# A change to a kernel

A Trainium2 kernel in Tile. Each change is traced through the code before it is run; then its result is given, and at the end why.

## The inputs

From the reference program:

~~~python
D_MODEL = 2048
BATCH = 1
SEQ = 256
DEPTH = 1
CHUNK = 64
N_MIXERS = 2
EPS = 1e-6
GLA_HEADS = 4
GLA_KEY_WIDTH = D_MODEL // 2
GLA_VAL_WIDTH = D_MODEL
GLA_DK = GLA_KEY_WIDTH // GLA_HEADS
GLA_DV = GLA_VAL_WIDTH // GLA_HEADS
GLA_GATE_RANK = 16
GLA_GATE_TEMP = 16.0
GLA_IN_WIDTH = 2 * GLA_KEY_WIDTH + 2 * GLA_VAL_WIDTH + GLA_GATE_RANK
S5_WIDTH = D_MODEL // 2
S5_GROUP = 16
S5_GROUPS = S5_WIDTH // S5_GROUP
S5_STATE = 64
S5_DT_MIN = 1e-3
S5_DT_MAX = 1e-1
S5_EIG_CLIP = -1e-4
MLP_HIDDEN = 4 * D_MODEL
kernel_name = "hybrid_gla_s5_stream_block"
~~~

The reference program's inputs, by name, type and shape:

~~~text
x: float32 [1, 256, 2048]
gla_norm: float32 [1, 2048]
gla_w_in: float32 [1, 2048, 6160]
gla_w_gate_up: float32 [1, 16, 1024]
gla_b_gate: float32 [1, 1024]
gla_o_norm: float32 [1, 512]
gla_w_out: float32 [1, 2048, 2048]
s5_norm: float32 [0, 2048]
s5_w_in: float32 [0, 2048, 1024]
s5_lam_re: float32 [0, 64, 64]
s5_lam_im: float32 [0, 64, 64]
s5_log_dt: float32 [0, 64]
s5_b_re: float32 [0, 64, 64, 16]
s5_b_im: float32 [0, 64, 64, 16]
s5_c_re: float32 [0, 64, 16, 64]
s5_c_im: float32 [0, 64, 16, 64]
s5_d: float32 [0, 1024]
s5_w_out: float32 [0, 1024, 4096]
mlp_norm: float32 [1, 2048]
mlp_w_up: float32 [1, 2048, 8192]
mlp_w_down: float32 [1, 8192, 2048]
final_norm: float32 [2048]
~~~

## The kernel

This version passes the check below.

~~~python
from collections import deque
from contextlib import ExitStack
import concourse.bass as bass
import concourse.tile as tile
from concourse import mybir
from concourse._compat import with_exitstack
from concourse.masks import make_identity
F32 = mybir.dt.float32
F32R = mybir.dt.float32r
AF = mybir.ActivationFunctionType
ALU = mybir.AluOpType
P = 128
T = 256
NT = T // P
D = 2048
KT = D // P
HEADS = 4
DK = 256
DV = 512
KEYW = HEADS * DK
RANK = 16
CHUNK = 64
GATE_TEMP = 16.0
HID = 8192
EPS = 1e-6
G = 1024
GT = 512
WMAX = G + RANK
SLOT = 1088
OFF = 48
ROUNDS = HID // D
WARM = 9
FINE = 3
@with_exitstack
def tile_gla_mlp(ctx, tc, x, xt, cols, w_vg, w_in, w_gate, w_out, w_up, w_down, final_norm, out):
    nc = tc.nc
    const = ctx.enter_context(tc.tile_pool(name="const", bufs=1))
    big = ctx.enter_context(tc.tile_pool(name="big", bufs=2))
    mid = ctx.enter_context(tc.tile_pool(name="mid", bufs=1))
    wpool = ctx.enter_context(tc.tile_pool(name="wpool", bufs=4))
    tmp = ctx.enter_context(tc.tile_pool(name="tmp", bufs=2))
    st = ctx.enter_context(tc.tile_pool(name="st", bufs=4))
    acc_p = ctx.enter_context(tc.tile_pool(name="acc_p", bufs=6, space=bass.MemoryType.PSUM))
    aux_p = ctx.enter_context(tc.tile_pool(name="aux_p", bufs=2, space=bass.MemoryType.PSUM))
    def acc_banks(n):
        return [acc_p.tile([P, 512], F32, tag="acc", name="acc") for _ in range(n)]
    def aux_bank():
        return aux_p.tile([P, 512], F32, tag="aux", name="aux")
    side = deque()
    def pump(n=1):
        with tc.issue_after(last_hi[0].ins), tc.issue_after(last_lo[0].ins):
            for _ in range(n):
                if side:
                    side.popleft()()
    def flush():
        while side:
            side.popleft()()
    last_load, last_hi, last_lo = [None], [None], [None]
    def slots(off=0):
        return [wpool.tile([P, SLOT], F32R, tag=i, name=i)[:, off:] for i in ("hi", "lo")]
    def parts(raw, n, to, pieces=None):
        hi, lo = to
        for s in (slice(*p) for p in pieces or [(0, n)]):
            last_hi[0] = nc.scalar.copy(hi[:, s], raw[:, s])
            last_lo[0] = nc.vector.tensor_tensor(lo[:, s], raw[:, s], hi[:, s].bitcast(F32), op=ALU.subtract)
        return hi, lo
    def weights(src, n, pieces=None, room=None, skip=0, keep=False, off=0):
        to = room or slots(off)
        raw = wpool.tile([P, WMAX], F32, tag="raw", name="raw", bufs=5)
        for s in (slice(*p) for p in pieces or [(0, n)]):
            dst = raw[:, s]
            if len(src.shape) == 3:
                dst = dst.rearrange("p (i c) -> p i c", i=2)
                last_load[0] = nc.sync.dma_start(out=dst, in_=src)
            else:
                last_load[0] = nc.sync.dma_start(out=dst, in_=src[:, s])
        both = parts(raw, n, to, pieces or [(skip, n)])
        return (raw, both) if keep else both
    def halves(o, x, w, first, last):
        n = w.shape[-1]
        for c in range(0, n, T) if n % T == 0 else (0,):
            m = slice(c, c + T) if n % T == 0 else slice(0, n)
            nc.tensor.matmul(o[:, m], x, w[:, m], start=first and c == 0, stop=last, skip_group_check=True)
    def natural(ah, al, source, n, cuts, pumps=1, ahead=None, even=(0, 8)):
        acc = acc_banks(NT * len(cuts))
        acc = [acc[t * len(cuts) : (t + 1) * len(cuts)] for t in range(NT)]
        for kt in range(KT):
            wh, wl = weights(source(kt), n, ahead and ahead(kt), off=0 if kt in even else 16)
            for t in range(NT):
                sh, sl = (a[:, kt, t * P : (t + 1) * P] for a in (ah, al))
                for i, (s, w) in enumerate(((sh, wh), (sh, wl), (sl, wh))):
                    for c, (lo, hi) in enumerate(cuts):
                        halves(acc[t][c], s, w[:, lo:hi], kt == 0 and i == 0, kt == KT - 1 and i == 2)
            if kt < KT - 1:
                pump(pumps)
        return acc
    def turned(ah, al, w, c0, even=(0, 4)):
        acc = acc_banks(GT // P // 2)
        for kp in range(KT // 2):
            wh, wl = weights(w[2 * kp * P : 2 * (kp + 1) * P, c0 : c0 + GT].rearrange("(i p) c -> p i c", p=P), 2 * GT, off=0 if kp in even else OFF)
            for i in range(2):
                kt = 2 * kp + i
                for j in range(GT // P):
                    s = slice(i * GT + j * P, i * GT + (j + 1) * P)
                    o = acc[j // 2][:, j % 2 * T : (j % 2 + 1) * T]
                    for n, (u, m) in enumerate(((wh, ah), (wh, al), (wl, ah))):
                        nc.tensor.matmul(
                            o, u[:, s], m[:, kt], start=kt == 0 and n == 0 and j % 2 == 0,
                            stop=kt == KT - 1 and n == 2, skip_group_check=True,
                        )
                if kt < KT - 1:
                    pump()
        return acc
    HALF = [(0, 512), (512, 1024)]
    def rows(w, c0, n=G, r0=0):
        return lambda kt: w[r0 + kt * P : r0 + (kt + 1) * P, c0 : c0 + n]
    colt = const.tile([P, 44], F32, name="colt")
    nc.scalar.dma_start(out=colt, in_=cols)
    g1 = lambda kt: colt[:, kt : kt + 1]
    g2 = lambda kt: colt[:, KT + kt : KT + kt + 1]
    go = lambda i: colt[:, 2 * KT + i : 2 * KT + i + 1]
    bg = lambda i: colt[:, 2 * KT + 4 + i : 2 * KT + 5 + i]
    ones = const.tile([P, P], F32, name="ones")
    nc.vector.memset(ones, 1.0)
    warm = aux_bank()
    for _ in range(WARM):
        nc.tensor.matmul(warm[:, :P], ones, ones, start=True, stop=True)
    one = const.tile([P, 1], F32, name="one")
    nc.scalar.copy(one, ones[:, :1])
    ident = const.tile([P, P], F32, name="ident")
    make_identity(nc, ident)
    mhalf = const.tile([P, 1], F32, name="mhalf")
    nc.gpsimd.memset(mhalf, -0.5)
    kab = big.tile([P, 2, 8, T], F32, tag="C", name="kab")
    zz = big.tile([P, 2, 8, T], F32, tag="C", name="zz")
    xth, xtl = (big.tile([P, KT, T], F32R, tag="A" + i, name="x" + i, bufs=1) for i in "hl")
    xv = xt.rearrange("(kt p) t -> p kt t", p=P)
    xr = zz.rearrange("p a b t -> p (a b) t")
    cuts = [(0, 264), (264, 528), (528, WMAX)]
    x_done = [0]
    x_loads = {0: 1, 1: 2, 2: 3, 3: 4, 4: 6, 5: 8, 6: 12, 8: KT}
    def input_tile(kt):
        if kt in x_loads:
            s = slice(0 if kt == 0 else x_done[0], x_loads[kt])
            nc.sync.dma_start(out=xr[:, s, :], in_=xv[:, s, :])
            x_done[0] = x_loads[kt]
        nc.scalar.activation(xth[:, kt, :], xr[:, kt, :], AF.Copy, scale=g1(kt))
        nc.vector.scalar_tensor_tensor(
            xtl[:, kt, :], xr[:, kt, :], g1(kt), xth[:, kt, :].bitcast(F32), op0=ALU.mult, op1=ALU.subtract
        )
        return cuts if kt == 0 else [(0, 528), (528, WMAX)] if kt < FINE else None
    h = const.tile([P, NT, D], F32, name="h")
    GR = 64 + RANK
    wgu = mid.tile([GR, KEYW], F32, tag="db", name="wgu")
    wgs = mid.tile([GR, KEYW], F32R, tag="qt", name="wgs")
    r1 = const.tile([P, NT], F32, name="r1")
    r1k = const.tile([P, NT], F32, name="r1k")
    def clear_gate():
        nc.gpsimd.memset(wgu, 0.0)
        nc.gpsimd.memset(gn, 0.0)
    def load_h(t, half):
        c = slice(half * G, (half + 1) * G)
        with tc.issue_after(last_load[0].ins):
            nc.sync.dma_start(out=h[:, t, c], in_=x[t * P : (t + 1) * P, c])
    def load_gate():
        for p in (0, 32, 64):
            nc.scalar.dma_start(out=wgu[p : p + RANK, :], in_=w_gate)
    ms1 = st.tile([P, NT], F32, name="ms1")
    def rsqrt(dst, ms):
        nc.gpsimd.tensor_tensor(dst, ms, mhalf, op=ALU.pow)
    def token_ssq(t):
        nc.scalar.activation(
            kab[:, 0].rearrange("p b c -> p (b c)"), h[:, t, :], AF.Square,
            accum_out=ms1[:, t : t + 1],
        )
    def token_rsqrt():
        nc.vector.tensor_scalar(ms1, ms1, 1.0 / D, EPS, op0=ALU.mult, op1=ALU.add)
        for t in range(NT):
            rsqrt(r1[:, t : t + 1], ms1[:, t : t + 1])
        nc.vector.tensor_scalar(r1k, r1, DK ** -0.5, None, op0=ALU.mult)
    def split_gate():
        nc.scalar.copy(wgs, wgu)
        nc.vector.tensor_tensor(wgs[64:GR, :], wgu[64:GR, :], wgs[64:GR, :].bitcast(F32), op=ALU.subtract)
    nothing = lambda: None
    side.extend([clear_gate] + [nothing] * 4 + [load_gate] + [nothing] * 2 + [split_gate])
    side.extend([lambda t=t, c=c: load_h(t, c) for t in range(NT) for c in range(2)])
    side.extend([lambda: token_ssq(0), lambda: (token_ssq(1), token_rsqrt())])
    vh = big.tile([P, NT, D], F32R, tag="B", name="vh")
    vl = big.tile([P, NT, D], F32R, tag="B", name="vl")
    gn = const.tile([P, NT, GR], F32, name="gn")
    def put_v(bank, n, t, c0):
        nc.scalar.activation(vh[:, t, c0 : c0 + n], bank[:, :n], AF.Copy, scale=r1[:, t : t + 1])
        nc.vector.scalar_tensor_tensor(
            vl[:, t, c0 : c0 + n], bank[:, :n], r1[:, t : t + 1],
            vh[:, t, c0 : c0 + n].bitcast(F32), op0=ALU.mult, op1=ALU.subtract,
        )
    acc = natural(xth, xtl, rows(w_vg, 0, WMAX), WMAX, cuts, ahead=input_tile)
    flush()
    for t in range(NT):
        put_v(acc[t][0], 264, t, 0)
        put_v(acc[t][1], 264, t, 264)
        put_v(acc[t][2], 496, t, 528)
        for p in (0, 32, 64):
            nc.scalar.activation(gn[:, t, p : p + RANK], acc[t][2][:, 496:512], AF.Copy, scale=r1[:, t : t + 1])
    gt = const.tile([GR, T], F32R, name="gt")
    db = None
    dq = const.tile([P, 8, 2], F32, name="dq")
    z0, z1 = (zz[:, i].rearrange("p a t -> p (a t)") for i in range(2))
    z1v = zz[:, 1].rearrange("p a (b s) -> p a b s", b=2)
    z0v = zz[:, 0].rearrange("p a (b s) -> p a b s", b=2)
    z0c = zz[:, 0].rearrange("p a (b s) -> p a b s", b=4)
    def turn_gate():
        b = aux_bank()
        for t in range(NT):
            nc.tensor.transpose(b[:GR, t * P : (t + 1) * P], gn[:, t, :], ident)
        nc.scalar.copy(gt, b[:GR, :T])
        m = slice(32, 32 + RANK)
        nc.vector.tensor_tensor(gt[m, :], b[m, :T], gt[m, :].bitcast(F32), op=ALU.subtract)
    def gate_logits(i):
        b = aux_bank()
        for j in range(2):
            c = 2 * i + j
            nc.tensor.matmul(b[:, j * T : (j + 1) * T], wgs[:, c * P : (c + 1) * P], gt, start=True, stop=True)
        for j in range(2):
            c = 2 * i + j
            o = slice(c * T, (c + 1) * T)
            s = b[:, j * T : (j + 1) * T]
            nc.scalar.activation(z0[:, o], s, AF.Abs, bias=bg(c))
            nc.vector.tensor_scalar(z1[:, o], s, bg(c), 0.0, op0=ALU.add, op1=ALU.min)
    def part(i):
        return slice(i * KEYW, (i + 1) * KEYW), slice(4 * i, 4 * i + 4)
    def gate_exp():
        nc.scalar.activation(z0, z0, AF.Exp, scale=-1.0)
    def gate_ln():
        nc.scalar.activation(z0, z0, AF.Ln, bias=1.0)
    def gate_log(i):
        o, _ = part(i)
        nc.vector.tensor_tensor(z1[:, o], z1[:, o], z0[:, o], op=ALU.subtract)
    def gate_scan(c):
        for lo, hi, before in ((0, P, 0.0), (T - CHUNK, T, 0.0), (P, T - CHUNK, zz[:, 0, c, T - 1 :])):
            nc.vector.tensor_tensor_scan(
                zz[:, 0, c, lo:hi], ones[:, : hi - lo], zz[:, 1, c, lo:hi], before, op0=ALU.mult, op1=ALU.add
            )
    def gate_spans(i):
        _, c = part(i)
        end = z0c[:, c, 1:3, CHUNK - 1 :].to_broadcast([P, 4, 2, P])
        nc.vector.tensor_tensor(z1v[:, c], end, z0v[:, c], op=ALU.subtract)
    def gate_spans_even():
        nonlocal db
        db = mid.tile([P, 8, 2, CHUNK], F32, tag="db", name="db")
        end = z0c[:, :, 0::3, CHUNK - 1 :].to_broadcast([P, 8, 2, CHUNK])
        nc.vector.tensor_tensor(db, end, z0c[:, :, 0::3, :], op=ALU.subtract)
    def gate_decays():
        nc.scalar.activation(z1, z1, AF.Exp, scale=1.0 / GATE_TEMP)
    def gate_decays_even():
        nc.scalar.activation(db, db, AF.Exp, scale=1.0 / GATE_TEMP)
        nc.scalar.activation(dq, z0v[:, :, 1, CHUNK - 1 :: CHUNK], AF.Exp, scale=1.0 / GATE_TEMP)
    gate = [turn_gate]
    gate += [lambda i=i: gate_logits(i) for i in range(4)]
    gate += [gate_exp, gate_ln]
    gate += [lambda i=i: gate_log(i) for i in range(2)]
    gate += [lambda c=c: gate_scan(c) for c in range(8)]
    gate += [lambda i=i: gate_spans(i) for i in range(2)]
    gate += [gate_spans_even, gate_decays, gate_decays_even]
    for g in gate:
        side.extend([g, nothing])
    def decay_k(c):
        kc = kab[:, 0, c].rearrange("p (b s) -> p b s", b=4)
        kb = kab[:, 1, c, :P].rearrange("p (b s) -> p b s", b=2)
        nc.vector.tensor_tensor(kb, kc[:, 0::3], db[:, c], op=ALU.mult)
        nc.vector.tensor_tensor(kab[:, 0, c], kab[:, 0, c], zz[:, 1, c], op=ALU.mult)
    for half in range(2):
        acc = turned(xth, xtl, w_in, KEYW + half * GT)
        for b in range(2):
            c0 = 4 * half + 2 * b
            nc.scalar.copy(kab[:, 0, c0 : c0 + 2], acc[b].rearrange("p (i t) -> p i t", i=2))
    side.extend([lambda c=c: decay_k(c) for c in range(8)])
    QW = T + 3 * CHUNK
    qt = mid.tile([P, 8, QW], F32, tag="qt", name="qt")
    def extend_q(c):
        nc.scalar.copy(qt[:, c, T : T + CHUNK], qt[:, c, CHUNK:P])
        nc.vector.tensor_tensor(
            qt[:, c, T + CHUNK :].rearrange("p (b s) -> p b s", b=2),
            qt[:, c, P:T].rearrange("p (b s) -> p b s", b=2),
            dq[:, c, :].unsqueeze(2).to_broadcast([P, 2, CHUNK]),
            op=ALU.mult,
        )
    for half in range(2):
        acc = turned(xth, xtl, w_in, half * GT)
        for b in range(2):
            c0 = 4 * half + 2 * b
            nc.scalar.copy(qt[:, c0 : c0 + 2, :T], acc[b].rearrange("p (i t) -> p i t", i=2))
        side.extend([lambda c=c: extend_q(c) for c in range(4 * half, 4 * half + 4)])
    ath = [None] * HEADS
    atl = [None] * HEADS
    def scores(hd):
        ba, bb = aux_bank(), aux_bank()
        c0 = 2 * hd
        def mm(o, k, q):
            for c in range(2):
                nc.tensor.matmul(o, kab[:, k[0], c0 + c, k[1] : k[1] + P], q(qt[:, c0 + c]), start=c == 0, stop=c == 1)
        mm(bb[:, P:T], (1, 0), lambda q: q[:, :T].rearrange("p (b s) -> p b s", b=4)[:, 0::3])
        mm(ba[:, CHUNK:T], (0, 0), lambda q: q[:, T:])
        mm(bb[:, :P], (0, P), lambda q: q[:, P:T])
        a_h = tmp.tile([P, 3 * P], F32R, tag="ath", name="ath", bufs=4)
        a_l = tmp.tile([P, 3 * P], F32R, tag="atl", name="atl", bufs=4)
        first, last = slice(0, CHUNK), slice(CHUNK, P)
        for t, parts, b, src, dst, n in (
            (0, slice(0, P), ba, CHUNK, CHUNK, 3 * CHUNK),
            (0, first, bb, P, 0, CHUNK),
            (1, slice(0, P), bb, 0, T, CHUNK),
            (1, last, bb, T - CHUNK, T + CHUNK, CHUNK),
        ):
            o = slice(dst, dst + n)
            nc.scalar.activation(a_h[parts, o], b[parts, src : src + n], AF.Copy, scale=r1[parts, t : t + 1])
            nc.vector.scalar_tensor_tensor(
                a_l[parts, o], b[parts, src : src + n], r1[parts, t : t + 1], a_h[parts, o].bitcast(F32),
                op0=ALU.mult, op1=ALU.subtract,
            )
        for a in (a_h, a_l):
            nc.gpsimd.memset(a[last, :CHUNK].bitcast(F32), 0.0)
            nc.gpsimd.memset(a[first, T + CHUNK :].bitcast(F32), 0.0)
        ath[hd], atl[hd] = a_h, a_l
    side.extend([lambda: None] + [lambda hd=hd: scores(hd) for hd in range(HEADS)])
    acc = natural(xth, xtl, rows(w_in, 3 * KEYW), G, HALF)
    flush()
    for t in range(NT):
        for c in range(2):
            put_v(acc[t][c], 512, t, G + 512 * c)
    on = big.tile([P, NT, D], F32, tag="C", name="on")
    def attend(hd, t):
        o = aux_bank()
        blocks = [(0, 0)] if t == 0 else [(0, P), (1, T)]
        vs = slice(hd * DV, (hd + 1) * DV)
        n = 0
        for src, lo in blocks:
            a_h, a_l = (a[hd][:, lo : lo + P] for a in (ath, atl))
            for s, v in ((a_h, vh), (a_h, vl), (a_l, vh)):
                nc.tensor.matmul(o, s, v[:, src, vs], start=n == 0, stop=n == 3 * len(blocks) - 1)
                n += 1
        ss = st.tile([P, 1], F32, tag="oss", name="oss")
        sq = tmp.tile([P, DV], F32, tag="t512", name="sq", bufs=3)
        nc.scalar.activation(sq, o, AF.Square, scale=r1k[:, t : t + 1], accum_out=ss)
        nc.vector.tensor_scalar(ss, ss, 1.0 / DV, EPS, op0=ALU.mult, op1=ALU.add)
        rs = st.tile([P, 1], F32, tag="ors", name="ors")
        rsqrt(rs, ss)
        nc.vector.tensor_scalar(on[:, t, vs], o, r1k[:, t : t + 1], rs, op0=ALU.mult, op1=ALU.mult)
    side.extend([lambda: None] + [lambda hd=hd, t=t: attend(hd, t) for hd in range(HEADS) for t in range(NT)])
    oth = otl = None
    def gate_out(acc, c0):
        for t in range(NT):
            for c in range(2):
                lo = c0 + 512 * c
                s = tmp.tile([P, 512], F32, tag="t512", name="sr", bufs=3)
                nc.scalar.activation(s, acc[t][c], AF.Silu, scale=r1[:, t : t + 1])
                nc.vector.tensor_tensor(on[:, t, lo : lo + 512], on[:, t, lo : lo + 512], s, op=ALU.mult)
    def turn(src, dh, dl, gain, q):
        b = aux_bank()
        for i in range(2):
            kt = 2 * q + i
            for t in range(NT):
                nc.tensor.transpose(b[:, i * T + t * P : i * T + (t + 1) * P], src[:, t, kt * P : (kt + 1) * P], ident)
        for i in range(2):
            kt = 2 * q + i
            s = b[:, i * T : (i + 1) * T]
            nc.scalar.activation(dh[:, kt, :], s, AF.Copy, scale=gain(kt))
            nc.vector.scalar_tensor_tensor(
                dl[:, kt, :], s, gain(kt), dh[:, kt, :].bitcast(F32), op0=ALU.mult, op1=ALU.subtract
            )
    acc = natural(xth, xtl, rows(w_in, 4 * KEYW), G, HALF)
    flush()
    gate_out(acc, 0)
    oth = big.tile([P, KT, T], F32R, tag="B", name="oth")
    otl = big.tile([P, KT, T], F32R, tag="B", name="otl")
    gain_o = lambda kt: go(kt % 4)
    side.extend([lambda: None] + [lambda q=q: turn(on, oth, otl, gain_o, q) for q in range(4)])
    acc = natural(xth, xtl, rows(w_in, 5 * KEYW), G, HALF)
    flush()
    gate_out(acc, G)
    side.extend([lambda q=q: turn(on, oth, otl, gain_o, q) for q in range(4, 8)])
    hs = const.tile([P, NT, 4], F32, name="hs")
    def add_h(acc, c0):
        for t in range(NT):
            for c in range(2):
                lo = c0 + 512 * c
                nc.vector.tensor_tensor(h[:, t, lo : lo + 512], acc[t][c], h[:, t, lo : lo + 512], op=ALU.add)
    def ssq_h(c0):
        for t in range(NT):
            for c in range(2):
                lo = c0 + 512 * c
                sq = tmp.tile([P, 512], F32, tag="t512", name="sq", bufs=3)
                nc.scalar.activation(sq, h[:, t, lo : lo + 512], AF.Square, accum_out=hs[:, t, lo // 512 : lo // 512 + 1])
    acc = natural(oth, otl, rows(w_out, 0), G, HALF)
    flush()
    add_h(acc, 0)
    hth, htl = (big.tile([P, KT, T], F32R, tag="A" + i, name="h" + i, bufs=1) for i in "hl")
    side.extend([lambda: None] + [lambda q=q: turn(h, hth, htl, g2, q) for q in range(4)])
    side.append(lambda: ssq_h(0))
    acc = natural(oth, otl, rows(w_out, G), G, HALF)
    flush()
    add_h(acc, G)
    side.extend([lambda q=q: turn(h, hth, htl, g2, q) for q in range(4, 8)])
    r2 = const.tile([P, NT], F32, name="r2")
    def scale2():
        ssq_h(G)
        ms2 = st.tile([P, NT], F32, name="ms2")
        nc.vector.reduce_sum(ms2, hs, axis=mybir.AxisListType.X)
        nc.vector.tensor_scalar(ms2, ms2, 1.0 / D, EPS, op0=ALU.mult, op1=ALU.add)
        for t in range(NT):
            rsqrt(r2[:, t : t + 1], ms2[:, t : t + 1])
    def scale2_row():
        b = aux_bank()
        for t in range(NT):
            d = tmp.tile([P, P], F32, tag="t512", name="diag", bufs=3)
            nc.vector.tensor_scalar(d, ident, r2[:, t : t + 1], None, op0=ALU.mult)
            nc.tensor.matmul(b[:, t * P : (t + 1) * P], ones, d, start=True, stop=True)
        nc.scalar.copy(r2row, b[:, :T])
    side.extend([scale2, nothing, scale2_row])
    A11, A12, A21, A22, S3, S1, S2, S4 = range(8)
    KP = KT // 2
    work = mid.tile([P, 3 * G + T], F32, tag="qt", name="work")
    r2row = work[:, 3 * G :]
    work = work[:, : 3 * G].rearrange("p (b c) -> p b c", b=3)
    ends = mid.tile([P, 4, T], F32, tag="db", name="ends")
    def up(r, q, act):
        acc = turned(hth, htl, w_up, r * D + q * GT, even=() if r else (0, 4) if q == 0 else (0,))
        flush()
        f = work[:, 2].rearrange("p (f s) -> p f s", f=8)
        for b in range(2):
            s = tmp.tile([P, 2, T], F32, tag="t512", name="su", bufs=3)
            nc.vector.scalar_tensor_tensor(
                s, acc[b].rearrange("p (i t) -> p i t", i=2), 0.0, r2row.unsqueeze(1).to_broadcast([P, 2, T]),
                op0=ALU.max, op1=ALU.mult,
            )
            nc.scalar.activation(
                f[:, :4].rearrange("p (t i) s -> p i t s", t=2), s.rearrange("p i (t s) -> p i t s", t=2), AF.Square
            )
            sub = lambda o, x, y: nc.vector.tensor_tensor(o, x, y, op=ALU.subtract)
            sub(f[:, S3 : S1 + 1], f[:, A21 : A21 + 1].to_broadcast([P, 2, P]), f[:, A11 : A22 + 1 : 3])
            sub(f[:, S2], f[:, A11], f[:, S1])
            sub(f[:, S4], f[:, A12], f[:, S2])
            oh, ol = (act[q][:, b, i].rearrange("p f s -> p (f s)") for i in range(2))
            nc.scalar.copy(oh, work[:, 2])
            nc.vector.tensor_tensor(ol, work[:, 2], oh.bitcast(F32), op=ALU.subtract)
    def stationary(act, kp, f):
        return [act[kp // 2][:, kp % 2, i, f] for i in range(2)]
    def take(bank, t, lo, n):
        nc.vector.tensor_tensor(h[:, t, lo : lo + n], bank, h[:, t, lo : lo + n], op=ALU.add)
    PLAIN = (0, 1)
    def down(r, half, act):
        c0 = half * G
        plain = [aux_bank(), aux_bank()] if half == 0 else acc_banks(2)
        b32, b74 = acc_banks(2) if half == 0 else [aux_bank(), aux_bank()]
        b16, b50 = acc_banks(2)
        left, right = slice(0, T), slice(T, 2 * T)
        used = set()
        def product(bank, o, a, w, m, last):
            for i, (x, y) in enumerate(((0, 0), (0, 1), (1, 0))):
                halves(bank[:, o], a[x], w[y][:, m], bank.name not in used, last and i == 2)
                used.add(bank.name)
        for kp in range(KP):
            last = kp == KP - 1
            at = lambda f: stationary(act, kp, f)
            w = rows(w_down, c0, G, r * D)
            blocks = lambda i, wi: [
                product(plain[t], slice(0, 512), at((A11, A21)[t] + i), wi, slice(512, G), last and i == 1) for t in range(NT)
            ]
            if kp in PLAIN:
                for i in range(2):
                    wi = weights(w(2 * kp + i), G)
                    blocks(i, wi)
                    product(b32, slice(0, 512), at(A11 + i), wi, slice(0, 512), False)
                    product(b50, right, at(A21 + i), wi, left, False)
                    product(b74, right, at(A21 + i), wi, right, False)
                    pump()
                continue
            raw0, w0 = weights(w(2 * kp), G, skip=T, keep=True)
            product(b16, left, at(A11), w0, right, last)
            blocks(0, w0)
            pump()
            raw1, w1 = weights(w(2 * kp + 1), G, keep=True)
            u = work[:, kp % 2].rearrange("p (f s) -> p f s", f=4)
            add = lambda o, x, y: nc.vector.tensor_tensor(o, x, y, op=ALU.add)
            add(u[:, 0], raw0[:, left], raw0[:, right])
            add(u[:, 1], raw0[:, left], raw1[:, left])
            add(u[:, 2], u[:, 0], raw1[:, left])
            add(u[:, 3], u[:, 2], raw1[:, right])
            wu = parts(work[:, kp % 2], G, slots())
            product(b32, right, at(A12), w1, right, last)
            product(b32, left, at(S4), w1, left, last)
            blocks(1, w1)
            product(b50, left, at(S1), wu, slice(0, T), last)
            product(b74, left, at(S3), wu, slice(T, 2 * T), last)
            product(b16, right, at(S2), wu, slice(2 * T, 3 * T), last)
            product(b74, right, at(A22), wu, slice(3 * T, G), last)
            if not last:
                pump()
        flush()
        for t in range(NT):
            take(plain[t], t, c0 + 512, 512)
        tt = lambda o, x, y: nc.vector.tensor_tensor(o, x, y, op=ALU.subtract)
        nc.scalar.copy(ends[:, 1], b16[:, left])
        tt(ends[:, 3], ends[:, 1], b16[:, right])
        tt(ends[:, 0], b50[:, left], ends[:, 3])
        tt(ends[:, 2], ends[:, 3], b74[:, left])
        take(b32, 0, c0, 512)
        take(b74, 1, c0, 512)
        take(b50[:, right], 1, c0, T)
        for t in range(NT):
            hv = h[:, t, c0 : c0 + 512].rearrange("p (i s) -> p i s", i=2)
            nc.vector.tensor_tensor(hv, hv, ends[:, 0 : t + 2 : t + 1], op=ALU.add)
    for r in range(ROUNDS):
        act = [big.tile([P, 4 * G + 64], F32R, tag="BC"[q // 2], name="act")[:, OFF:-16] for q in range(D // GT)]
        act = [a.rearrange("p (b i f s) -> p b i f s", b=2, i=2, f=8) for a in act]
        for q in range(D // GT):
            up(r, q, act)
        down(r, 0, act)
        if r < ROUNDS - 1:
            down(r, 1, act)
    fb = mid.tile([P, D], F32, tag="qt", name="fb")
    nc.scalar.dma_start(out=fb, in_=final_norm.unsqueeze(0).to_broadcast([P, D]))
    hf = big.tile([P, NT, D], F32, tag="Ah", name="hf", bufs=1)
    fs = const.tile([P, NT, 6], F32, name="fs")
    n_fs = [0] * NT
    def finish(t, lo, n):
        sq = tmp.tile([P, 512], F32, tag="t512", name="sqf", bufs=3)
        nc.scalar.activation(sq[:, :n], h[:, t, lo : lo + n], AF.Square, accum_out=fs[:, t, n_fs[t] : n_fs[t] + 1])
        n_fs[t] += 1
        nc.vector.tensor_tensor(hf[:, t, lo : lo + n], h[:, t, lo : lo + n], fb[:, lo : lo + n], op=ALU.mult)
    side.extend([nothing] * 2 + [lambda t=t, c=c: finish(t, 512 * c, 512) for t in range(NT) for c in range(2)])
    cuts = [HALF, [(0, 512), (512, 768), (768, 1024)]]
    acc = [acc_banks(len(cuts[t])) for t in range(NT)]
    LAST, ROOM = 6, 2
    room = big.tile([P, 2, ROOM, G], F32R, tag="Al", name="room", bufs=1)
    def last_step(kt, w, t, c):
        lo, hi = cuts[t][c]
        a = stationary(act, kt // 2, 2 * t + kt % 2)
        for i, (x, y) in enumerate(((0, 0), (0, 1), (1, 0))):
            halves(acc[t][c], a[x], w[y][:, lo:hi], kt == 0 and i == 0, kt == KT - 1 and i == 2)
    held = []
    for kt in range(KT):
        k = kt - KT + ROOM
        w = weights(rows(w_down, G, G, (ROUNDS - 1) * D)(kt), G, room=k >= 0 and [room[:, i, k, :] for i in range(2)])
        if kt < KT - LAST:
            for t in range(NT):
                for c in range(len(cuts[t])):
                    last_step(kt, w, t, c)
            pump()
        else:
            held.append((kt, w))
    flush()
    for t in range(NT):
        for c, (lo, hi) in enumerate(cuts[t]):
            for kt, w in held:
                last_step(kt, w, t, c)
            if hi == G:
                some = st.tile([P, 1], F32, tag="some", name="some")
                nc.vector.reduce_sum(some, fs[:, t, : n_fs[t]], axis=mybir.AxisListType.X)
                nc.vector.tensor_scalar(some, some, 1.0 / D, EPS, op0=ALU.mult, op1=ALU.add)
            take(acc[t][c][:, : hi - lo], t, G + lo, hi - lo)
            finish(t, G + lo, hi - lo)
        sf = st.tile([P, 1], F32, tag="sf", name="sf")
        nc.vector.tensor_scalar(sf, fs[:, t, n_fs[t] - 1 : n_fs[t]], 1.0 / D, some, op0=ALU.mult, op1=ALU.add)
        rf = st.tile([P, 1], F32, tag="rf", name="rf")
        rsqrt(rf, sf)
        for on_act, lo, hi in ((0, 0, 512), (1, 1280, 1664), (0, 512, 1024), (1, 1664, 2048), (0, 1024, 1280)):
            s = hf[:, t, lo:hi]
            if on_act:
                nc.scalar.activation(s, s, AF.Copy, scale=rf)
            else:
                nc.vector.tensor_scalar(s, s, rf, None, op0=ALU.mult)
            (nc.scalar if on_act else nc.sync).dma_start(out=out[t * P : (t + 1) * P, lo:hi], in_=s)
def kernel(**inputs):
    import numpy as _np
    import concourse.bacc as _bacc
    import concourse.tile as _tile
    from concourse import mybir as _mybir
    from concourse.bass_utils import run_bass_kernel_spmd as _run
    def of(name):
        return _np.asarray(inputs[name])
    order = [0, 1, 3, 2]
    x = of("x").reshape(-1, CHUNK, D)[order].reshape(T, D)
    w_in = of("gla_w_in").reshape(D, -1)
    cols = [of(n).reshape(-1, P) for n in ("gla_norm", "mlp_norm", "gla_o_norm", "gla_b_gate")]
    given = {
        "x": x,
        "xt": x.T,
        "cols": _np.concatenate(cols).T,
        "w_vg": _np.concatenate([w_in[:, 2 * KEYW : 3 * KEYW], w_in[:, 6 * KEYW :]], axis=1),
        "w_in": w_in,
        "w_gate": of("gla_w_gate_up").reshape(RANK, KEYW),
        "w_out": of("gla_w_out").reshape(D, D),
        "w_up": of("mlp_w_up").reshape(D, HID),
        "w_down": of("mlp_w_down").reshape(HID, D),
        "final_norm": of("final_norm").reshape(D),
    }
    nc = _bacc.Bacc("TRN2", target_bir_lowering=False, num_devices=1)
    arrays, args = {}, []
    for name, a in given.items():
        a = _np.ascontiguousarray(a)
        arrays[f"in_{name}"] = a
        args.append(nc.dram_tensor(f"in_{name}", a.shape, _mybir.dt.from_np(a.dtype), kind="ExternalInput").ap())
    args.append(nc.dram_tensor("out_0", (T, D), _mybir.dt.float32, kind="ExternalOutput").ap())
    with _tile.TileContext(nc, schedule_with_timeline_sim=True) as tc:
        tile_gla_mlp(tc, *args)
    r = _run(nc, [arrays], core_ids=[0])
    return r.results[0]["out_0"].reshape(-1, CHUNK, D)[order].reshape(1, T, D)
~~~

## The check

Each version is built for the chip and then run in the instruction-level simulator with its race detector on. The run must end, and the outputs must be finite and agree with the reference within bounds. A version can fail by a data race, a semaphore race, a deadlock, NaN or inf, wrong values, a read of memory that it has not written, or a refusal by the build. The simulator fills memory that was never written with NaN and refuses most reads of bytes that still belong to an earlier tile. Tile gives a tile its slot at its first write; tiles of one tag take their slots in the order in which the code first writes them, while other ready work may be reordered; a deadlock over slots is found when the kernel is built.

## Change 1, to the kernel above

~~~diff
--- before.py
+++ after.py
@@ -27,7 +27,9 @@
 GT = 512
 WMAX = G + RANK
 SLOT = 1088
-OFF = 48
+OFF = 16
+WRAP = 16
+ROW = 288
 ROUNDS = HID // D
 WARM = 9
 FINE = 3
@@ -85,7 +87,7 @@
         acc = acc_banks(NT * len(cuts))
         acc = [acc[t * len(cuts) : (t + 1) * len(cuts)] for t in range(NT)]
         for kt in range(KT):
-            wh, wl = weights(source(kt), n, ahead and ahead(kt), off=0 if kt in even else 16)
+            wh, wl = weights(source(kt), n, ahead and ahead(kt), off=OFF if kt in even else 0)
             for t in range(NT):
                 sh, sl = (a[:, kt, t * P : (t + 1) * P] for a in (ah, al))
                 for i, (s, w) in enumerate(((sh, wh), (sh, wl), (sl, wh))):
@@ -94,7 +96,7 @@
             if kt < KT - 1:
                 pump(pumps)
         return acc
-    def turned(ah, al, w, c0, even=(0, 4)):
+    def turned(ah, al, w, c0, even=(0,)):
         acc = acc_banks(GT // P // 2)
         for kp in range(KT // 2):
             wh, wl = weights(w[2 * kp * P : 2 * (kp + 1) * P, c0 : c0 + GT].rearrange("(i p) c -> p i c", p=P), 2 * GT, off=0 if kp in even else OFF)
@@ -133,10 +135,22 @@
     nc.gpsimd.memset(mhalf, -0.5)
     kab = big.tile([P, 2, 8, T], F32, tag="C", name="kab")
     zz = big.tile([P, 2, 8, T], F32, tag="C", name="zz")
-    xth, xtl = (big.tile([P, KT, T], F32R, tag="A" + i, name="x" + i, bufs=1) for i in "hl")
+    xth, xtl = (
+        big.tile([P, KT * ROW + 32], F32R, tag="A" + i, name="x" + i, bufs=1)[:, OFF : OFF + KT * ROW]
+        .rearrange("p (k t) -> p k t", t=ROW)
+        for i in "hl"
+    )
+    xts = [a[:, :, WRAP : WRAP + T] for a in (xth, xtl)]
+    def wrap_input():
+        nc.scalar.copy(xth[:, :, T : T + WRAP], xth[:, :, :WRAP].bitcast(F32))
+        nc.vector.tensor_copy(xtl[:, :, T : T + WRAP], xtl[:, :, :WRAP].bitcast(F32))
+    def from_bank(dst, bank):
+        b = bank.rearrange("p (i t) -> p i t", i=2)
+        nc.scalar.copy(dst[:, :, WRAP:T], b[:, :, : T - WRAP])
+        nc.vector.tensor_copy(dst[:, :, :WRAP], b[:, :, T - WRAP :])
     xv = xt.rearrange("(kt p) t -> p kt t", p=P)
     xr = zz.rearrange("p a b t -> p (a b) t")
-    cuts = [(0, 264), (264, 528), (528, WMAX)]
+    cuts = [(0, 512), (512, 768), (768, WMAX)]
     x_done = [0]
     x_loads = {0: 1, 1: 2, 2: 3, 3: 4, 4: 6, 5: 8, 6: 12, 8: KT}
     def input_tile(kt):
@@ -144,11 +158,11 @@
             s = slice(0 if kt == 0 else x_done[0], x_loads[kt])
             nc.sync.dma_start(out=xr[:, s, :], in_=xv[:, s, :])
             x_done[0] = x_loads[kt]
-        nc.scalar.activation(xth[:, kt, :], xr[:, kt, :], AF.Copy, scale=g1(kt))
+        nc.scalar.activation(xth[:, kt, :T], xr[:, kt, :], AF.Copy, scale=g1(kt))
         nc.vector.scalar_tensor_tensor(
-            xtl[:, kt, :], xr[:, kt, :], g1(kt), xth[:, kt, :].bitcast(F32), op0=ALU.mult, op1=ALU.subtract
+            xtl[:, kt, :T], xr[:, kt, :], g1(kt), xth[:, kt, :T].bitcast(F32), op0=ALU.mult, op1=ALU.subtract
         )
-        return cuts if kt == 0 else [(0, 528), (528, WMAX)] if kt < FINE else None
+        return [(0, 256), (256, 512), cuts[1], cuts[2]] if kt == 0 else [(0, 512), (512, WMAX)] if kt < FINE else None
     h = const.tile([P, NT, D], F32, name="h")
     GR = 64 + RANK
     wgu = mid.tile([GR, KEYW], F32, tag="db", name="wgu")
@@ -184,7 +198,7 @@
     nothing = lambda: None
     side.extend([clear_gate] + [nothing] * 4 + [load_gate] + [nothing] * 2 + [split_gate])
     side.extend([lambda t=t, c=c: load_h(t, c) for t in range(NT) for c in range(2)])
-    side.extend([lambda: token_ssq(0), lambda: (token_ssq(1), token_rsqrt())])
+    side.extend([lambda: token_ssq(0), lambda: (token_ssq(1), token_rsqrt(), wrap_input())])
     vh = big.tile([P, NT, D], F32R, tag="B", name="vh")
     vl = big.tile([P, NT, D], F32R, tag="B", name="vl")
     gn = const.tile([P, NT, GR], F32, name="gn")
@@ -197,11 +211,11 @@
     acc = natural(xth, xtl, rows(w_vg, 0, WMAX), WMAX, cuts, ahead=input_tile)
     flush()
     for t in range(NT):
-        put_v(acc[t][0], 264, t, 0)
-        put_v(acc[t][1], 264, t, 264)
-        put_v(acc[t][2], 496, t, 528)
+        put_v(acc[t][0], 512, t, 0)
+        put_v(acc[t][1], 256, t, 512)
+        put_v(acc[t][2], 256, t, 768)
         for p in (0, 32, 64):
-            nc.scalar.activation(gn[:, t, p : p + RANK], acc[t][2][:, 496:512], AF.Copy, scale=r1[:, t : t + 1])
+            nc.scalar.activation(gn[:, t, p : p + RANK], acc[t][2][:, T : T + RANK], AF.Copy, scale=r1[:, t : t + 1])
     gt = const.tile([GR, T], F32R, name="gt")
     db = None
     dq = const.tile([P, 8, 2], F32, name="dq")
@@ -270,10 +284,10 @@
         nc.vector.tensor_tensor(kb, kc[:, 0::3], db[:, c], op=ALU.mult)
         nc.vector.tensor_tensor(kab[:, 0, c], kab[:, 0, c], zz[:, 1, c], op=ALU.mult)
     for half in range(2):
-        acc = turned(xth, xtl, w_in, KEYW + half * GT)
+        acc = turned(*xts, w_in, KEYW + half * GT)
         for b in range(2):
             c0 = 4 * half + 2 * b
-            nc.scalar.copy(kab[:, 0, c0 : c0 + 2], acc[b].rearrange("p (i t) -> p i t", i=2))
+            from_bank(kab[:, 0, c0 : c0 + 2], acc[b])
     side.extend([lambda c=c: decay_k(c) for c in range(8)])
     QW = T + 3 * CHUNK
     qt = mid.tile([P, 8, QW], F32, tag="qt", name="qt")
@@ -286,10 +300,10 @@
             op=ALU.mult,
         )
     for half in range(2):
-        acc = turned(xth, xtl, w_in, half * GT)
+        acc = turned(*xts, w_in, half * GT)
         for b in range(2):
             c0 = 4 * half + 2 * b
-            nc.scalar.copy(qt[:, c0 : c0 + 2, :T], acc[b].rearrange("p (i t) -> p i t", i=2))
+            from_bank(qt[:, c0 : c0 + 2], acc[b])
         side.extend([lambda c=c: extend_q(c) for c in range(4 * half, 4 * half + 4)])
     ath = [None] * HEADS
     atl = [None] * HEADS
@@ -370,8 +384,10 @@
     acc = natural(xth, xtl, rows(w_in, 4 * KEYW), G, HALF)
     flush()
     gate_out(acc, 0)
-    oth = big.tile([P, KT, T], F32R, tag="B", name="oth")
-    otl = big.tile([P, KT, T], F32R, tag="B", name="otl")
+    oth, otl = (
+        big.tile([P, KT * T + 32], F32R, tag="B", name="ot" + i)[:, OFF : OFF + KT * T].rearrange("p (k t) -> p k t", t=T)
+        for i in "hl"
+    )
     gain_o = lambda kt: go(kt % 4)
     side.extend([lambda: None] + [lambda q=q: turn(on, oth, otl, gain_o, q) for q in range(4)])
     acc = natural(xth, xtl, rows(w_in, 5 * KEYW), G, HALF)
@@ -510,7 +526,7 @@
             hv = h[:, t, c0 : c0 + 512].rearrange("p (i s) -> p i s", i=2)
             nc.vector.tensor_tensor(hv, hv, ends[:, 0 : t + 2 : t + 1], op=ALU.add)
     for r in range(ROUNDS):
-        act = [big.tile([P, 4 * G + 64], F32R, tag="BC"[q // 2], name="act")[:, OFF:-16] for q in range(D // GT)]
+        act = [big.tile([P, 4 * G + 32], F32R, tag="BC"[q // 2], name="act")[:, OFF:-16] for q in range(D // GT)]
         act = [a.rearrange("p (b i f s) -> p b i f s", b=2, i=2, f=8) for a in act]
         for q in range(D // GT):
             up(r, q, act)
@@ -594,7 +610,7 @@
         "w_down": of("mlp_w_down").reshape(HID, D),
         "final_norm": of("final_norm").reshape(D),
     }
-    nc = _bacc.Bacc("TRN2", target_bir_lowering=False, num_devices=1)
+    nc = _bacc.Bacc("TRN2", target_bir_lowering=False, num_devices=1, dynamic_dma_scratch_size=4096)
     arrays, args = {}, []
     for name, a in given.items():
         a = _np.ascontiguousarray(a)
~~~

### Trace

1. The diff, hunk by hunk.
- Constants: `OFF` 48 to 16, new `WRAP = 16`, `ROW = 288`.
- `natural`: the weight-slot offset becomes `OFF if kt in even else 0`. `turned`: `even=(0,)`.
- `xth`/`xtl`: tags Ah/Al, 16·288+32 = 4640 columns, viewed as [P, 16, 288]. New `xts`, `wrap_input`, `from_bank`, and `cuts` of widths 512/256/272.
- `input_tile`: writes `:T` of each row and returns new pieces.
- The last side entry also calls `wrap_input()`.
- `put_v` and `gn` take new bank columns.
- K and Q projections read `xts` and evacuate through `from_bank`.
- `oth`/`otl` and `act`: 4128 columns on tags B and C.
- `Bacc` gets `dynamic_dma_scratch_size=4096`.

2. Weight slots. `SLOT` is 1088. Offset 16 leaves 1072 columns; the widest use is `WMAX` = 1040, and `turned` uses 1024. Both `hi` and `lo` are sliced alike, and `parts` writes exactly what the matmuls read. With offset 0 there is still more room.

3. First cuts. Do the new pieces cover 0..1040? At kt=0: 0–256, 256–512, 512–768, 768–1040. At kt=1,2: 0–512, 512–1040. Later, `None` gives (0, 1040). In `halves`, width 512 splits into two of 256, width 256 is one, and width 272 is one whole matmul. All fit a 512-column bank. `start` is set only at c == 0 of the first product. That clears the bank's written-bits, so the second half, without start, overwrites on its first visit, as the Trainium skill's PSUM page describes for `first_mm`. The six acc tiles take the six acc banks.

4. Evacuation: `put_v` covers 0–512, 512–768 and 768–1024. The gate rank is source columns 1024–1040, which is bank 2 at 256–272, equal to `T : T + RANK`. Correct.

5. The rotation. `xts` is row columns 16..271. Column j < 240 is token j+16; columns 240..255 are row columns 256..271, copies of tokens 0..15. `from_bank` puts b[0:240] at dst 16:256 and b[240:256] at dst 0:16. This undoes the rotation. For `qt` the row is 448 wide and only columns 0..255 are written, as before. ScalarE and VectorE may both read PSUM and write SBUF; Tile serializes the pair on one bank.

6. Who writes row columns 256..271, and from what? Only `wrap_input`: `nc.scalar.copy(xth[:, :, T : T + WRAP], xth[:, :, :WRAP]...)`. Its source spans all sixteen rows kt=0..15, columns 0..15. Each row is written by `input_tile(kt)`, called inside `natural` as `ahead and ahead(kt)` at its own kt. Has row 15 been written when `wrap_input` is traced?

7. Count of the side queue before the first `natural`: `clear_gate` 1, four `nothing` to 5, `load_gate` 6, two `nothing` to 8, `split_gate` 9, four `load_h` to 13, `token_ssq(0)` 14, the tuple with `wrap_input()` 15. Nothing pumps or flushes before that call.

8. Count of pumps: `if kt < KT - 1: pump(pumps)` with pumps=1, once per kt = 0..14.
- kt=0: rows written {0}; pops entry 1.
- kt=7: rows 0..7; pops entry 8.
- kt=14: rows 0..14; pops entry 15, the tuple holding `wrap_input()`.
- kt=15: only now does `input_tile(15)` write `xth[:, 15, :T]` and `xtl[:, 15, :T]`.
The `flush()` after `natural` finds an empty queue, so it does not delay the wrap.

9. Could reordering by Tile rescue it? Dependencies follow traced order. The copy reads row 15 before the write to it is traced, so Tile records a write-after-read: `input_tile(15)` waits for the copy. The order is fixed the wrong way on every schedule. The x loads do not help: row 15 of `xr` is loaded at kt=8, but that is `zz`, not `xth`.

10. What does row 15 hold then? `xth` and `xtl` are the first tiles of tags Ah and Al (bufs=1), so no earlier tile owned the slot, and these columns were never written by the kernel. The copy reads never-written, NaN-filled bytes at columns 0..15 of row 15. The same holds for the VectorE copy of `xtl`. If the run went on, NaN would enter row columns 256..271, then every K and Q value of tokens 0..15.

11. Remaining places. Is the space still enough? A tags grow (4640−4096)·4 = 2176 bytes each, 4352 in total. B and C slots, sized by `act`, shrink from 16640 to 16512 bytes each, four slots, 512 in total. The net is +3840 bytes. The scratch argument asks for 4096 bytes where the default carveout is 16 KiB, which gives back 12288. No DMA here is issued from GpSimd. Whether the builder takes that keyword is not shown.

12. `act` slice: 4128−16−16 = 4096 columns, as the rearrange needs. `oth`: 16..4112 is 4096 columns. `room` (4096 columns) and `hf` (4096) fit the 4640-column A slots. `hth`/`htl` keep [P, KT, T]. The new copies stay on ScalarE and VectorE, with dim 0 as the partition and plain free steps.

13. Weighing. The layout, the rotation and the bank columns hold. One fault is certain on every schedule: `wrap_input` is pumped at kt=14 and reads row 15 of `xth`/`xtl` before `input_tile(15)`. NaN downstream is its consequence, so the read is met first. The forecast is a failure by a read of memory never written, with NaN as the nearest alternative name for it.

Verdict before the run: it reads memory that it has not written, or goes out of bounds (chance of passing: 4 in 100).

### Result

The version read memory that it had not written, or went out of bounds.

~~~text
RuntimeError: Attempt to read data for sbuf tensor xl_105 (id: 14) accessed memory that's partially uninitialized
~~~

## Trying a fix

Steps 8 to 10 found this fault. The message's `xl_105` is `xtl`, whose row 15 the VectorE copy in `wrap_input` reads too early. A repair must trace both copies after `input_tile(15)`; a direct call after `natural` does so whatever the queue's length.

~~~diff
--- before.py
+++ after.py
@@ -199,5 +199,5 @@
     side.extend([clear_gate] + [nothing] * 4 + [load_gate] + [nothing] * 2 + [split_gate])
     side.extend([lambda t=t, c=c: load_h(t, c) for t in range(NT) for c in range(2)])
-    side.extend([lambda: token_ssq(0), lambda: (token_ssq(1), token_rsqrt(), wrap_input())])
+    side.extend([lambda: token_ssq(0), lambda: (token_ssq(1), token_rsqrt())])
     vh = big.tile([P, NT, D], F32R, tag="B", name="vh")
     vl = big.tile([P, NT, D], F32R, tag="B", name="vl")
@@ -210,4 +210,5 @@
         )
     acc = natural(xth, xtl, rows(w_vg, 0, WMAX), WMAX, cuts, ahead=input_tile)
+    wrap_input()
     flush()
     for t in range(NT):
~~~

All sixteen rows of both tiles are now written before the copies are traced, and the first `turned` call still comes after them, so its moving operands are complete. No tile or byte is added, and the queue keeps its 15 entries. The remaining risk is a wrong value that the failed read hid, in the rotation or the new bank columns; both come out right when recounted, so a pass is likely. Chance of passing: 90 in 100.

The patched version passed the check.

The run confirms that the fault is gone and that no second one lay behind it in the simulator; the patched version was not run on a chip. The patch cures the fault and keeps the whole change. It gives up only the wrap's place in the side queue. A separate 16th queue entry, left to `flush()`, would also follow the row 15 write by the code, though no run tested that.

## Why change 1 failed

The deciding rule comes from the code and the checker: dependencies follow traced order, and a read traced before its write sees the old bytes. Before the change no copy spanned all rows: each step of the first `natural` read only the row that `input_tile(kt)` had just written, and `turned` came after the loop. A chip would be harmed: by the code, row 15 of the wrap would hold leftover SBUF bytes, and the K and Q projections of tokens 0..15 would use them (not run).

The trace in hindsight. Steps 7 and 8 decided it, and both recount correctly. Step 9 rightly saw that Tile keeps the traced order instead of repairing it. The space figures also recount: 2 · 544 · 4 = 4352 bytes of growth, less 4 · 128 = 512, is 3840. Step 11 left open whether the builder takes `dynamic_dma_scratch_size=4096`; the failing version reached the simulator and the patched version passed with the line untouched, so it does. That pass also supports, for the simulator, the rotation, the bank columns and the slot offsets of steps 2 to 5 and 12.

To carry over. When work that reads rows of a tile is hung on a side queue pumped inside the loop that writes those rows, count queue entries against pumps and check that the pop is traced after the write of the last row that the work reads.
